# A change to a kernel

A Trainium2 kernel in raw Bass. Each change is traced through the code before it is run; then its result is given, and at the end why.

## The inputs

From the reference program:

~~~python
D_MODEL = 1024
BATCH = 1
SEQ = 512
DEPTH = 1
CHUNK = 64
Q_BLOCK = 128
MLA_HEADS = 8
MLA_NOPE = 64
MLA_ROPE = 32
MLA_V = 64
MLA_Q_RANK = 384
MLA_KV_RANK = 256
ROPE_THETA = 10000.0
RWKV_HEADS = 8
RWKV_HEAD = 64
RWKV_WIDTH = RWKV_HEADS * RWKV_HEAD
DECAY_RANK = 64
AAA_RANK = 64
GATE_RANK = 128
GN_EPS = 64e-5
N_GROUPS = 4
EXPERTS_PER_GROUP = 8
N_EXPERTS = N_GROUPS * EXPERTS_PER_GROUP
TOP_K_IN_GROUP = 2
EXPERT_FF = 256
RMS_EPS = 1e-6
N_BRANCHES = 2
NEG_INF = -1e30
MLA_IN = MLA_Q_RANK + MLA_KV_RANK + MLA_ROPE
RWKV_IN = 3 * RWKV_WIDTH + DECAY_RANK + AAA_RANK + GATE_RANK
GATE_IN = N_BRANCHES * D_MODEL
IN_WIDTH = MLA_IN + RWKV_IN + GATE_IN
IN_SPLITS = (MLA_Q_RANK, MLA_Q_RANK + MLA_KV_RANK, MLA_IN, MLA_IN + RWKV_IN)
RWKV_SPLITS = (RWKV_WIDTH, 2 * RWKV_WIDTH, 3 * RWKV_WIDTH, 3 * RWKV_WIDTH + DECAY_RANK, 3 * RWKV_WIDTH + DECAY_RANK + AAA_RANK)
kernel_name = 'hybrid_mla_rwkv7_hmoe_block'
~~~

The reference program's inputs, by name, type and shape:

~~~text
x: float32 [1, 512, 1024]
c: float32 [1, 1024]
positions: int32 [1, 512]
w_ada: float32 [1, 1024, 6144]
b_ada: float32 [1, 6144]
g_pre_mix: float32 [1, 1024]
g_post_mix: float32 [1, 1024]
g_pre_ffn: float32 [1, 1024]
g_post_ffn: float32 [1, 1024]
w_in: float32 [1, 1024, 4512]
g_cq: float32 [1, 384]
w_uq: float32 [1, 384, 768]
g_ckv: float32 [1, 256]
w_ukv: float32 [1, 256, 1024]
w_o_mla: float32 [1, 512, 1024]
mu_shift: float32 [1, 1792]
w_decay_up: float32 [1, 64, 512]
decay_bias: float32 [1, 512]
w_a_up: float32 [1, 64, 512]
a_bias: float32 [1, 512]
w_g_up: float32 [1, 128, 512]
k_k: float32 [1, 512]
k_a: float32 [1, 512]
r_k: float32 [1, 8, 64]
lnx_w: float32 [1, 512]
lnx_b: float32 [1, 512]
w_o_rwkv: float32 [1, 512, 1024]
w_out: float32 [1, 1024, 1024]
w_router_group: float32 [1, 1024, 4]
b_router_group: float32 [1, 4]
w_router_expert: float32 [1, 1024, 32]
b_router_expert: float32 [1, 32]
w_exp_gate: float32 [1, 32, 1024, 256]
w_exp_up: float32 [1, 32, 1024, 256]
w_exp_down: float32 [1, 32, 256, 1024]
~~~

## The kernel

This version passes the check below. Parts that the changes do not touch are left out, as marked.

~~~python
import math
from contextlib import ExitStack
import numpy as np
import concourse.bass as bass
from concourse import mybir
F32 = mybir.dt.float32
I32 = mybir.dt.int32
ALU = mybir.AluOpType
ACT = mybir.ActivationFunctionType
AX = mybir.AxisListType
P = 128
S = 512
D = 1024
NT = S // P
ND = D // P
HEADS = 8
NOPE, ROPE, VD = 64, 32, 64
QR, KVR = 384, 256
RW = 512
NJ = RW // P
ZR = 3 * RW + 64 + 64 + 128
NZ = ZR // P
C_CKV, C_KR, C_ZR = QR, QR + KVR, QR + KVR + ROPE
C_GATE = C_ZR + ZR
NE, NG, EG, FF = 32, 4, 8, 256
ATT_SCALE = 1.0 / math.sqrt(NOPE + ROPE)
RMS_EPS, GN_EPS = 1e-6, 64e-5
DECAY = -math.exp(-0.5)
CH = 128
NC = S // CH
LEVELS = 7
NEG = -1e30
ROPE_THETA = 10000.0
ROUND = 1.5 * 2.0 ** 23
TWO_PI = 2 * math.pi
ROWS = {}
# ... lines 37 to 42 left out
NROWS = _at
def two_pi_parts():
    def short(x, bits):
        m, e = math.frexp(x)
        return math.ldexp(round(m * 2 ** bits) / 2 ** bits, e)
    a = short(TWO_PI, 11)
    b = short(TWO_PI - a, 11)
    return a, b, float(np.float32(TWO_PI - a - b))
def job_list():
    jobs = ["par", "ada0", "ada1", "ada2", "ada3"]
    jobs += [f"xT{j}" for j in range(ND)]
    jobs += ["cq0", "cq1", "cq2", "cqss", "ckv0", "ckv1", "ckvss", "kr", "krs"]
    jobs += ["ada4"]
    jobs += [f"z{j}" for j in range(0, 4)] + ["ada5"]
    jobs += [f"z{j}" for j in range(4, 8)] + ["ada6"]
    jobs += [f"z{j}" for j in range(8, 12)] + ["ada7"]
    jobs += ["z12", "z13"]
    for t in range(2):
        jobs += [f"qr{t}", f"qs{t}"]
    jobs += [f"qn{j}" for j in range(4)] + [f"kn{j}" for j in range(4)] + [f"v{i}" for i in range(NT)]
    jobs += [f"ada{c}" for c in range(8, 12)]
    units = [(h, q) for h in range(HEADS) for q in range(NT)]
    for u in range(len(units) + 2):
        if u < len(units):
            jobs.append("s%d_%d" % units[u])
        if u >= 2:
            h, q = units[u - 2]
            jobs.append(f"t{h}_{q}")
            if q == NT - 1:
                jobs.append(f"o{h}")
    jobs += [f"uw{j}" for j in range(NJ)] + [f"ua{j}" for j in range(NJ)] + [f"ug{j}" for j in range(NJ)]
    jobs += [f"kss{j}" for j in range(NJ)] + [f"bon{j}" for j in range(NJ)]
    for c in range(NC):
        for g in range(2):
            jobs += [f"mr{c}_{g}_{b}" for b in range(2)]
            jobs += [f"nr{c}_{g}_{b}" for b in range(2)]
        jobs += [f"tok{c}_{n}" for n in range(3)]
        jobs += [f"x{c}_{g}" for g in range(2)]
        for l in range(1, LEVELS):
            jobs += [f"p{c}_{l}_{g}" for g in range(2)]
            if l < LEVELS - 1:
                jobs += [f"dx{c}_{l}_{g}" for g in range(2)]
            jobs += [f"dt{c}_{l}_{g}" for g in range(2)]
        jobs += [f"rhs{c}_{g}" for g in range(2)] + [f"sa{c}"] + [f"y{c}_{g}" for g in range(2)]
        if c < NC - 1:
            jobs += [f"st{c}"]
    jobs += [f"gm{j}" for j in range(NJ)] + [f"gv{j}" for j in range(NJ)]
    for hf in range(2):
        for k in ("ga", "gb", "om", "or"):
            jobs += [f"{k}{hf}_{j}" for j in range(4)]
    jobs += [f"yo{i}_{n}" for i in range(NT) for n in range(2)]
    jobs += [f"hT{j}" for j in range(ND)]
    jobs += [f"lg{i}" for i in range(NT)]
    return jobs
def layer(nc, I, out):
    JOBS = {n: i for i, n in enumerate(job_list())}
    TP1, TP2, TP3 = two_pi_parts()
    with ExitStack() as ctx:
        arena = ctx.enter_context(nc.sbuf_tensor("arena", [P, 206 * 256], F32))
        ps = ctx.enter_context(nc.psum_tensor("ps", [P, 8, 512], F32))
        def at(kb, *shape):
            n = 1
            for s in shape:
                n *= s
            v = arena[:, int(kb * 256):int(kb * 256) + n]
            if len(shape) == 1:
                return v
            names = [chr(97 + i) for i in range(len(shape))]
            return v.rearrange(f"p ({' '.join(names)}) -> p {' '.join(names)}", **dict(zip(names, shape)))
        sems = {}
        def sem(name):
            if name not in sems:
                sems[name] = ctx.enter_context(nc.semaphore(name))
            return sems[name]
        psum_full = [sem(f"psum_full{b}") for b in range(8)]
        psum_free = [sem(f"psum_free{b}") for b in range(8)]
        SLOT, NSLOT = 16, 3
        HT = at(48, ND, S)
        X = at(64, NT, D)
        SQ = at(64, 5, S)
        Q, K, V = at(64, HEADS, S), at(80, HEADS, S), at(96, NT, RW)
        CQ, CKV, KR, KRS = at(104, 3, S), at(110, 2, S), at(114, S), at(116, S)
        OT = at(118, NJ, S)
        ZS = at(126, NZ, S)
        RAW = at(154, 4, S + 1)
        PROWS = at(104, P)
        IDXP, IDXF, IDXX = (at(k, P).bitcast(I32) for k in (104.5, 105, 105.5))
        POSI = at(106, S).bitcast(I32)
        ACC = at(163, 2, S)
        TR = at(167, 5, S)
        SWK = at(180, 8, 32)
        COS, SIN = at(181, S), at(183, S)
        PR, PT = at(163, 3, S), at(169, 2, NT, S)
        AR = at(64, NJ, NC, 2, CH)
        CUM = KT = at(80, NJ, S)
        RESET = BT = at(88, NJ, S)
        G, SW, AA = at(96, NJ, S), at(104, NJ, S), at(154, NJ, S)
        T1, KK = at(163, NJ, S), at(171, NJ, S)
        RZ, KZ, VZ = ZS[:, 0:4], ZS[:, 4:8], ZS[:, 8:12]
        XI, XT, SA = at(104, HEADS, CH), at(108, HEADS, CH), at(112, HEADS, VD)
        BTOK, KTOK, VTOK, ST = at(114, RW), at(116, RW), at(150, RW), at(152, NJ, VD)
        TOK = [BTOK, KTOK, VTOK]
        MOFF = at(154, 2, HEADS, CH)
        MR, NR = at(163, HEADS, 2 * CH), at(171, HEADS, 2 * CH)
        P1, RHS = at(179, HEADS, CH), at(183, HEADS, VD)
        BONUS, YT = RZ, KZ
        GA, GB, MIX = at(163, 4, S), at(171, 4, S), at(80, ND, S)
        XN2, YACC, JUNK = at(126, NT, D), at(142, NT, D), at(104, D)
        ACTT, SIL, TUP = at(80, 2, 2, S), at(88, 2, 2, S), at(108, S)
        IDENT, XU, MASKS, MASK2 = at(185, P), at(185.5, P), at(186, LEVELS, P), at(189.5, 2, P)
        BO, BOM, ONES, PAR = at(190.5, P), at(191, P), at(191.5, P), at(192, P)
        GROW = at(192.5, 2, D)
        COLS = at(200.5, 160)
        MODA1, MODB1, MODA2, MODB2 = (COLS[:, 8 * i:8 * i + 8] for i in range(4))
        OMKA, SS2, RS2, SIGN = COLS[:, 32:36], COLS[:, 36:40], COLS[:, 40:44], COLS[:, 44:45]
        SSY, SS4 = COLS[:, 48:56], COLS[:, 56:60]
        SILC, SS, RSTD = COLS[:, 64:72], COLS[:, 72:76], COLS[:, 76:80]
        RSUM, RINV = COLS[:, 96:128], COLS[:, 128:160]
        WR = at(201.25, ND, 36)
        MX, NMX = at(202.5, 32), at(202.75, 32)
        MID, FDEC = at(203, NJ, NC), at(203.25, NJ, NC)
        COMB = at(203.5, NT, NE)
        BR = at(204, 36)
        LOGITS = at(163, NT, 36)
        GHOT, GEXP = at(164, NT, NG), at(164.25, NT, NG)
        EIN, ETMP, HOT1, HOT2 = (at(164.5 + 0.25 * k, NT, EG) for k in range(4))
        GMX, PSEL, EMX1, EMX2, E21, W1, TMX, DUM = (at(165.5 + 0.0625 * k, NT) for k in range(8))
        RANKW, CB = at(166, 8), at(166.25, 2, NT)
        EW = [(at(24 * s, ND, FF), at(24 * s + 8, ND, FF), at(24 * s + 16, 2, D)) for s in range(2)]
        def par(v, j=None):
            a, k = ROWS[v]
            return PAR[:, a:a + k] if j is None else PAR[:, a + j:a + j + 1]
        def wsrc(w, c0, n, k=ND):
            return w[:, c0:c0 + n].rearrange("(k p) n -> p k n", p=P)
        W = {n: I[n][0] for n in ("w_ada", "w_in", "w_uq", "w_ukv", "w_o_mla", "w_o_rwkv", "w_out")}
# ... lines 178 to 187 left out
        for hf in range(2):
# ... lines 189 to 193 left out
        SEQ = {n: i for i, (n, _, _) in enumerate(items)}
        NPARTS = {"uq": 12, "ukv": 4, "ups": 3, "oo0": 2, "oo1": 2}
# ... lines 196 to 204 left out
        def wbuf(name, *shape):
            return at(SLOT * (SEQ[name] % NSLOT), *shape)
        def wait_weights(eng, name):
            i = SEQ[name]
            eng.wait_ge(sem(f"w_landed{i % NSLOT}"), landed[i])
        def full(eng, job):
            n = JOBS[job]
            eng.wait_ge(psum_full[n % 8], n // 8 + 1)
        def bank_of(job):
            return JOBS[job] % 8
        def bank(job):
            return ps[:, JOBS[job] % 8, :]
        block = ctx.enter_context(nc.Block())
        LAST_JOB = {"cq": "cq2", "kv": "krs", "r": "z3", "k": "z7", "vv": "z11", "wag": "z13", "uq": "qn3",
                    "ukv": "v3", "ups": "ug3", "ga0": "ga0_3", "ga1": "ga1_3", "gb0": "gb0_3", "gb1": "gb1_3",
                    "oo0": "or0_3", "oo1": "or1_3", "wo0": "yo3_0", "wo1": "yo3_1"}
        UNITS = [(h, q) for h in range(HEADS) for q in range(NT)]
        BASE = [sum(1 for n in JOBS.values() if n % 8 == b) for b in range(8)]
        N0 = len(JOBS)
        def MOE_SEQ(n):
            return sum(1 for m in range(N0, n) if m % 8 == n % 8)
        def drained(eng, job):
            n = JOBS[job]
            eng.wait_ge(psum_free[n % 8], n // 8 + 1)
        def flat(name):
            v = I[name]
            return v.rearrange("a h c -> a (h c)") if len(v.shape) == 3 else v
        @block.sync
        def _(sp):
            for name, (a, k) in ROWS.items():
                sp.dma_start(PROWS[a:a + k, :], flat(name).rearrange("a (k p) -> (a k) p", p=P)).then_inc(sem("rows_landed"), 16)
            sp.dma_start(POSI, I["positions"].partition_broadcast(P).rearrange("p a s -> p (a s)")).then_inc(sem("pos_landed"), 16)
            sp.dma_start(X, I["x"][0].rearrange("(i p) d -> p i d", p=P)).then_inc(sem("x_landed"), 16)
            for i, (name, who, src) in enumerate(items):
# ... lines 239 to 270 left out
                if name == "ada3":
                    sp.dma_start(GROW[:, 0, :], I["g_post_mix"].partition_broadcast(P).rearrange("p a s -> p (a s)")).then_inc(sem("grow_landed"), 16)
                    sp.dma_start(GROW[:, 1, :], I["g_post_ffn"].partition_broadcast(P).rearrange("p a s -> p (a s)")).then_inc(sem("grow_landed"), 16)
                    sp.dma_start(WR[:, :, 0:NG], wsrc(I["w_router_group"][0], 0, NG)).then_inc(sem("wr_landed"), 16)
                    sp.dma_start(WR[:, :, NG:], wsrc(I["w_router_expert"][0], 0, NE)).then_inc(sem("wr_landed"), 16)
                    sp.dma_start(BR[0:1, 0:NG], I["b_router_group"]).then_inc(sem("wr_landed"), 16)
                    sp.dma_start(BR[0:1, NG:], I["b_router_expert"]).then_inc(sem("wr_landed"), 16)
            full(sp, f"y{NC - 1}_1")
            sp.dma_start(X, I["x"][0].rearrange("(i p) d -> p i d", p=P)).then_inc(sem("x_landed"), 16)
            full(sp, "yo3_1")
            with sp.Fori(0, NE // 2) as i:
                for s in range(2):
                    last = N0 + 12 * s + 11
                    sp.wait_ge(psum_full[last % 8], BASE[last % 8] + 3 * i + MOE_SEQ(last) - 2)
                    e = i * 2 + s
                    ew = sem(f"expert_landed{s}")
                    sp.dma_start(EW[s][0], I["w_exp_gate"][0, bass.ds(e, 1)].rearrange("a (k p) n -> p (a k) n", p=P)).then_inc(ew, 16)
                    sp.dma_start(EW[s][1], I["w_exp_up"][0, bass.ds(e, 1)].rearrange("a (k p) n -> p (a k) n", p=P)).then_inc(ew, 16)
                    sp.dma_start(EW[s][2], I["w_exp_down"][0, bass.ds(e, 1)].rearrange("a (k p) n -> p (a k) n", p=P)).then_inc(ew, 16)
            for i in range(NT):
                sp.wait_ge(sem("out_ready"), i + 1)
                sp.dma_start(out[0, i * P:(i + 1) * P, :], X[:, i, :]).then_inc(sem("out_stored"), 16)
            sp.wait_ge(sem("out_stored"), 16 * NT)
        @block.gpsimd
        def _(pool):
            step = [0]
            def link(ins):
                step[0] += 1
                ins.then_inc(sem("pool_step"), 1)
                pool.wait_ge(sem("pool_step"), step[0])
            nc.gpsimd.iota(IDXP, [[0, P]], base=0, channel_multiplier=1).then_inc(sem("iota"), 1)
            pool.wait_ge(sem("iota"), 1)
            nc.gpsimd.iota(IDXF, [[1, P]], base=0, channel_multiplier=0).then_inc(sem("iota"), 1)
            pool.wait_ge(sem("iota"), 2)
            nc.gpsimd.memset(ONES, 1.0).then_inc(sem("ones"), 1)
            pool.wait_ge(sem("ones"), 1)
            link(nc.gpsimd.memset(RAW[:, :, 0:1], 0.0))
            wait_weights(pool, "kv")
            kv = wbuf("kv", ND, 288)
            link(nc.gpsimd.tensor_copy(SWK[:, :, 0:16], kv[:, :, 272:288]))
            nc.gpsimd.tensor_copy(SWK[:, :, 16:32], kv[:, :, 256:272]).then_inc(sem("swk"), 1)
            pool.wait_ge(sem("swk"), 1)
            full(pool, "z0")
            link(nc.gpsimd.memset(Q[96:100], 1.0))
            link(nc.gpsimd.affine_select(out=Q[96:100], in_=Q[96:100], compare_op=ALU.is_ge, fill=0.0, base=0,
                                        pattern=[[0, HEADS], [1, S]], channel_multiplier=-P))
            link(nc.gpsimd.affine_select(out=Q[96:100], in_=Q[96:100], compare_op=ALU.is_ge, fill=0.0, base=63,
                                        pattern=[[0, HEADS], [-1, S]], channel_multiplier=P))
            link(nc.gpsimd.memset(K[96:100], NEG))
            link(nc.gpsimd.affine_select(out=K[96:100], in_=K[96:100], compare_op=ALU.is_ge, fill=0.0, base=-64,
                                        pattern=[[0, HEADS], [1, S]], channel_multiplier=-P))
            nc.gpsimd.affine_select(out=K[96:100], in_=K[96:100], compare_op=ALU.is_ge, fill=0.0, base=127, pattern=[[0, HEADS], [-1, S]], channel_multiplier=P).then_inc(sem("chunk_mask"), 1)
            pool.wait_ge(sem("chunk_mask"), 1)
            pool.wait_ge(sem("k_rope0"), 1)
            nc.gpsimd.tensor_copy(K[64:96, 1:HEADS, :], K[64:96, 0:1, :].to_broadcast([32, HEADS - 1, S])).then_inc(sem("k_rope"), 1)
            pool.wait_ge(sem("k_rope"), 1)
            for c in range(NC):
                if c > 0:
                    full(pool, f"sa{c - 1}")
                for g in range(2):
                    drained(pool, f"mr{c}_{g}_0")
                    drained(pool, f"mr{c}_{g}_1")
                    mt = MR[:, 4 * g:4 * g + 4, 0:CH]
                    xt = XT[:, 4 * g:4 * g + 4, :]
                    link(nc.gpsimd.tensor_tensor(xt, mt, MASKS[:, 0:1, :].to_broadcast([P, 4, CH]), ALU.mult))
                    nc.gpsimd.tensor_tensor(xt, xt, IDENT.unsqueeze(1).to_broadcast([P, 4, CH]), ALU.add).then_inc(sem("xt_start"), 1)
                    pool.wait_ge(sem("xt_start"), 2 * c + g + 1)
                for l in range(1, LEVELS):
                    for g in range(2):
                        if l > 2:
                            full(pool, f"p{c}_{l - 2}_{g}")
                        nc.gpsimd.tensor_tensor(MOFF[:, l % 2, 4 * g:4 * g + 4, :], MR[:, 4 * g:4 * g + 4, 0:CH], MASKS[:, l:l + 1, :].to_broadcast([P, 4, CH]), ALU.mult).then_inc(sem("moff"), 1)
                        pool.wait_ge(sem("moff"), 2 * ((LEVELS - 1) * c + l - 1) + g + 1)
        @block.tensor
        def _(pe):
            T = nc.tensor
            state = {"n": 0}
            def fill(job):
                n = JOBS[job]
                assert n == state["n"], (job, n, state["n"])
                state["n"] += 1
                if n >= 8:
                    pe.wait_ge(psum_free[n % 8], n // 8)
                return ps[:, n % 8, :]
            def project(job, lhs, rhs, n_k, o=None):
                b = fill(job)
                o = b if o is None else o(b)
                for k in range(n_k):
                    mm = T.matmul(o, lhs(k), rhs(k), start=(k == 0), stop=(k == n_k - 1))
                mm.then_inc(psum_full[bank_of(job)], 1)
# ... lines 361 to 374 left out
            pe.wait_ge(sem("rows_landed"), 16 * len(ROWS))
# ... lines 376 to 502 left out
                def stage(job, g, lhs, rhs):
                    b = fill(job)
                    for j in range(4):
                        mm = T.matmul(b[:, j * P:(j + 1) * P], lhs[:, 4 * g + j, :], rhs[:, 4 * g + j, :], start=True, stop=True)
                    mm.then_inc(psum_full[bank_of(job)], 1)
                for l in range(1, LEVELS):
                    for g in range(2):
                        pe.wait_ge(sem("moff"), 2 * ((LEVELS - 1) * c + l - 1) + g + 1)
# ... lines 511 to 597 left out
            pe.wait_ge(sem("xn2"), 4)
# ... lines 599 to 606 left out
            for i in range(NT):
# ... lines 608 to 610 left out
                mm = T.matmul(b[:, 0:36], ONES[0:1, :], BR[0:1, :], start=False, stop=True)
                mm.then_inc(psum_full[bank_of(f"lg{i}")], 1)
            with pe.Fori(0, NE // 2) as it:
                for s in range(2):
                    pe.wait_ge(sem(f"expert_landed{s}"), 48 * it + 48)
                    for m in range(12):
                        n = N0 + 12 * s + m
                        pe.wait_ge(psum_free[n % 8], BASE[n % 8] + 3 * it + MOE_SEQ(n))
                        b = ps[:, n % 8, :]
                        if m < 4:
                            w, t = EW[s][m // 2], m % 2
                            for k in range(ND):
                                mm = T.matmul(b, w[:, k, t * P:(t + 1) * P], HT[:, k, :], start=(k == 0), stop=(k == ND - 1))
                        else:
                            i, hf = (m - 4) // 2, (m - 4) % 2
                            if m == 4:
                                pe.wait_ge(sem("act_ready"), 4 * it + 2 * s + 2)
                            for k in range(2):
                                mm = T.matmul(b, ACTT[:, s, k, i * P:(i + 1) * P], EW[s][2][:, k, hf * 512:(hf + 1) * 512],
                                              start=(k == 0), stop=(k == 1))
                        mm.then_inc(psum_full[n % 8], 1)
        @block.scalar
        def _(act):
            step = [0]
            def link(ins):
                step[0] += 1
                ins.then_inc(sem("act_step"), 1)
                act.wait_ge(sem("act_step"), step[0])
            A = nc.scalar.activation
# ... lines 640 to 812 left out
            act.wait_ge(sem("emax"), 1)
            A(E21, E21, ACT.Exp).then_inc(sem("eexp"), 1)
            act.wait_ge(sem("eexp"), 1)
            with act.Fori(0, NE // 2) as it:
                for s in range(2):
                    for m in range(2):
                        n = N0 + 12 * s + m
                        act.wait_ge(psum_full[n % 8], BASE[n % 8] + 3 * it + MOE_SEQ(n) + 1)
                        A(SIL[:, s, m, :], ps[:, n % 8, :], ACT.Silu).then_inc(psum_free[n % 8], 1)
            act.wait_ge(sem("y_fin"), 1)
            for i in range(NT):
                link(A(JUNK, YACC[:, i, :], ACT.Square, accum_out=SS[:, i:i + 1]))
            nc.scalar.copy(SS, SS).then_inc(sem("fin_ss"), 1)
            act.wait_ge(sem("fin_ss"), 1)
            act.wait_ge(sem("fin_var"), 1)
            A(SS, SS, ACT.Sqrt).then_inc(sem("fin_sqrt"), 1)
            act.wait_ge(sem("fin_sqrt"), 1)
        @block.vector
        def _(dve):
            step = [0]
            def link(ins):
                step[0] += 1
                ins.then_inc(sem("dve_step"), 1)
                dve.wait_ge(sem("dve_step"), step[0])
            v = nc.vector
            dve.wait_ge(sem("iota"), 2)
# ... lines 839 to 957 left out
            def shift(j):
                drained(dve, f"z{j}")
                raw = RAW[:, j % 4, :]
                link(v.tensor_tensor(ZS[:, j, :], raw[:, 0:S], raw[:, 1:], ALU.subtract))
                v.scalar_tensor_tensor(ZS[:, j, :], ZS[:, j, :], par("mu_shift", j), raw[:, 1:], ALU.mult, ALU.add).then_inc(sem("zs"), 1)
                dve.wait_ge(sem("zs"), j + 1)
# ... lines 964 to 1161 left out
                v.tensor_scalar(XN2[:, i, :], X[:, i, :], RS2[:, i:i + 1], None, ALU.mult).then_inc(sem("xn2"), 1)
                dve.wait_ge(sem("xn2"), i + 1)
# ... lines 1164 to 1203 left out
            link(v.tensor_tensor(HOT1, HOT1, W1.unsqueeze(2).to_broadcast([P, NT, EG]), ALU.mult))
            link(v.tensor_tensor(HOT2, HOT2, E21.unsqueeze(2).to_broadcast([P, NT, EG]), ALU.mult))
            link(v.tensor_tensor(HOT1, HOT1, HOT2, ALU.add))
            for g in range(NG):
                link(v.tensor_tensor(COMB[:, :, g * EG:(g + 1) * EG], HOT1, GHOT[:, :, g:g + 1].to_broadcast([P, NT, EG]), ALU.mult))
            link(v.memset(YACC, 0.0))
            with dve.Fori(0, NE // 2) as it:
                for s in range(2):
                    cb = CB[:, s]
                    v.tensor_copy(cb, COMB[:, :, bass.ds(it * 2 + s, 1)].rearrange("p i o -> p (i o)")).then_inc(sem("comb_step"), 1)
                    for m in range(2, 12):
                        n = N0 + 12 * s + m
                        dve.wait_ge(psum_full[n % 8], BASE[n % 8] + 3 * it + MOE_SEQ(n) + 1)
                        b = ps[:, n % 8, :]
                        if m < 4:
                            g = n - 2
                            dve.wait_ge(psum_free[g % 8], BASE[g % 8] + 3 * it + MOE_SEQ(g) + 1)
                            v.tensor_tensor(ACTT[:, s, m - 2, :], b, SIL[:, s, m - 2, :], ALU.mult).then_inc(sem("act_ready"), 1)
                            dve.wait_ge(sem("act_ready"), 4 * it + 2 * s + m - 1)
                            v.tensor_copy(DUM, DUM).then_inc(psum_free[n % 8], 1)
                        else:
                            i, hf = (m - 4) // 2, (m - 4) % 2
                            y = YACC[:, i, hf * 512:(hf + 1) * 512]
                            if m == 4:
                                dve.wait_ge(sem("comb_step"), 2 * it + s + 1)
                            v.scalar_tensor_tensor(y, b, cb[:, i:i + 1], y, ALU.mult, ALU.add).then_inc(psum_free[n % 8], 1)
            v.tensor_copy(DUM, DUM).then_inc(sem("y_fin"), 1)
            dve.wait_ge(sem("y_fin"), 1)
            dve.wait_ge(sem("fin_ss"), 1)
            v.tensor_scalar(SS, SS, 1.0 / D, RMS_EPS, ALU.mult, ALU.add).then_inc(sem("fin_var"), 1)
            dve.wait_ge(sem("fin_var"), 1)
            dve.wait_ge(sem("fin_sqrt"), 1)
            link(v.reciprocal(SS, SS))
            for i in range(NT):
                link(v.scalar_tensor_tensor(YACC[:, i, :], YACC[:, i, :], SS[:, i:i + 1], GROW[:, 1, :], ALU.mult, ALU.mult))
                v.tensor_tensor(X[:, i, :], X[:, i, :], YACC[:, i, :], ALU.add).then_inc(sem("out_ready"), 1)
                dve.wait_ge(sem("out_ready"), i + 1)
_INS = ['x', 'c', 'positions', 'w_ada', 'b_ada', 'g_pre_mix', 'g_post_mix', 'g_pre_ffn', 'g_post_ffn',
        'w_in', 'g_cq', 'w_uq', 'g_ckv', 'w_ukv', 'w_o_mla', 'mu_shift', 'w_decay_up', 'decay_bias',
# ... lines 1243 to 1245 left out
def kernel(**inputs):
# ... lines 1247 to 1252 left out
    for name in _INS:
        a = _np.ascontiguousarray(inputs[name])
        arrays[f"in_{name}"] = a
        aps[name] = nc.dram_tensor(f"in_{name}", a.shape, _mybir.dt.from_np(a.dtype), kind="ExternalInput").ap()
    freq = _np.tile((ROPE_THETA ** (-_np.arange(0, ROPE, 2) / ROPE)).astype(_np.float32), 128 // (ROPE // 2))[None, :]
    arrays["rope_inv_freq"] = freq
    aps["inv_freq"] = nc.dram_tensor("rope_inv_freq", freq.shape, _mybir.dt.float32, kind="ExternalInput").ap()
    out = nc.dram_tensor("out_0", (1, S, D), _mybir.dt.float32, kind="ExternalOutput").ap()
# ... lines 1261 to 1264 left out
~~~

## The check

Each version is built for the chip and then run in the instruction-level simulator with its race detector on. The run must end, and the outputs must be finite and agree with the reference within bounds. A version can fail by a data race, a semaphore race, a deadlock, NaN or inf, wrong values, a read of memory that it has not written, or a refusal by the build. The simulator fills memory that was never written with NaN and refuses most reads of bytes that still belong to an earlier tile. The race detector takes semaphore waits and drains, with what follows from them, as order. Queue order serves between TensorE's matmuls and transposes, except in the row-tile case below; on another engine it does not order a compute instruction's write after an earlier compute instruction's read, whatever the distance. It also counts as data races, when nothing orders them, two engines on one PSUM bank and 32-partition quadrant, reads included; two matmuls from different row tiles of one tiling mode into one bank and quadrant; and two Pool instructions in which different Q7 cores both read or both write the same 16 partitions, the cores being counted from each operand's start partition. A wait on an engine's compute instruction covers its earlier compute instructions. Most reads of SBUF or PSUM bytes last written under another tensor's name are refused, padding included.

## Change 1, to the kernel above

~~~diff
--- before.py
+++ after.py
@@ -5,6 +5,7 @@
 from concourse import mybir
 F32 = mybir.dt.float32
 I32 = mybir.dt.int32
+U32 = mybir.dt.uint32
 ALU = mybir.AluOpType
 ACT = mybir.ActivationFunctionType
 AX = mybir.AxisListType
@@ -29,6 +30,10 @@
 CH = 128
 NC = S // CH
 LEVELS = 7
+CAP = 128
+XBLK = (2 * S - 1) // CAP
+NBLK = NE + XBLK
+FAR = 1 << 20
 NEG = -1e30
 ROPE_THETA = 10000.0
 ROUND = 1.5 * 2.0 ** 23
@@ -92,13 +97,16 @@
             jobs += [f"{k}{hf}_{j}" for j in range(4)]
     jobs += [f"yo{i}_{n}" for i in range(NT) for n in range(2)]
     jobs += [f"hT{j}" for j in range(ND)]
-    jobs += [f"lg{i}" for i in range(NT)]
+    jobs += [f"lg{i}" for i in range(NT)] + ["rank"]
     return jobs
 def layer(nc, I, out):
     JOBS = {n: i for i, n in enumerate(job_list())}
     TP1, TP2, TP3 = two_pi_parts()
     with ExitStack() as ctx:
         arena = ctx.enter_context(nc.sbuf_tensor("arena", [P, 206 * 256], F32))
+        XD = nc.dram_tensor("normed_tokens", [S, D], F32).ap()
+        YD = nc.dram_tensor("expert_rows", [2 * S, D], F32).ap()
+        TABD = nc.dram_tensor("block_table", [P * NBLK, 4], I32).ap()
         ps = ctx.enter_context(nc.psum_tensor("ps", [P, 8, 512], F32))
         def at(kb, *shape):
             n = 1
@@ -147,8 +155,13 @@
         P1, RHS = at(179, HEADS, CH), at(183, HEADS, VD)
         BONUS, YT = RZ, KZ
         GA, GB, MIX = at(163, 4, S), at(171, 4, S), at(80, ND, S)
-        XN2, YACC, JUNK = at(126, NT, D), at(142, NT, D), at(104, D)
-        ACTT, SIL, TUP = at(80, 2, 2, S), at(88, 2, 2, S), at(108, S)
+        XN2, YS, JUNK = at(126, NT, D), at(126, NT, D), at(104, D)
+        TUP = at(108, S)
+        XG, HG, YB = at(48, 3, D), at(104, 3, ND, P), at(142, 3, D)
+        SIL, ACTB, ACTT = at(154, 3, FF), at(157, 3, FF), at(160, 3, 2, P)
+        EW = [(at(k, ND, 2, FF), at(k + 16, 2, D)) for k in (0, 24, 80)]
+        GU_BANK = (2, 3, 7)
+        YL = at(0, NT, 2, D)
         IDENT, XU, MASKS, MASK2 = at(185, P), at(185.5, P), at(186, LEVELS, P), at(189.5, 2, P)
         BO, BOM, ONES, PAR = at(190.5, P), at(191, P), at(191.5, P), at(192, P)
         GROW = at(192.5, 2, D)
@@ -167,8 +180,19 @@
         GHOT, GEXP = at(164, NT, NG), at(164.25, NT, NG)
         EIN, ETMP, HOT1, HOT2 = (at(164.5 + 0.25 * k, NT, EG) for k in range(4))
         GMX, PSEL, EMX1, EMX2, E21, W1, TMX, DUM = (at(165.5 + 0.0625 * k, NT) for k in range(8))
-        RANKW, CB = at(166, 8), at(166.25, 2, NT)
-        EW = [(at(24 * s, ND, FF), at(24 * s + 8, ND, FF), at(24 * s + 16, 2, D)) for s in range(2)]
+        RANKW = at(166, 8)
+        SEL = at(170, 3, NT, NE)
+        RANK, CNT = at(171.5, NT, NE), at(172, NE)
+        EXTRA, INCL, EIDX, STMP = at(172.25, NE), at(172.5, NE), at(172.75, NE), at(173, NT, NE)
+        RK, EK, XK, QK, QT = (at(173.5 + 0.03125 * k, NT) for k in range(5))
+        OVT, OVS, BIDX = at(174, XBLK, NE), at(182, XBLK), at(182.25, XBLK)
+        OVE, OVN = at(182.5, XBLK).bitcast(I32), at(182.75, 1).bitcast(I32)
+        TOK4, EIDI, BIDI = at(183, NT).bitcast(I32), at(183.25, NE).bitcast(I32), at(183.5, XBLK).bitcast(I32)
+        REC = at(184, 2, NT, 4).bitcast(I32)
+        ROWI = at(184.25, 2, NT).bitcast(I32)
+        GI, SR = at(184.375, 3, 4).bitcast(I32), at(184.5, 3, 4).bitcast(I32)
+        TAB = at(166.25, NBLK, 4).bitcast(I32)
+        DEFT = at(179, NBLK, 4).bitcast(I32)
         def par(v, j=None):
             a, k = ROWS[v]
             return PAR[:, a:a + k] if j is None else PAR[:, a + j:a + j + 1]
@@ -220,9 +244,6 @@
                     "oo0": "or0_3", "oo1": "or1_3", "wo0": "yo3_0", "wo1": "yo3_1"}
         UNITS = [(h, q) for h in range(HEADS) for q in range(NT)]
         BASE = [sum(1 for n in JOBS.values() if n % 8 == b) for b in range(8)]
-        N0 = len(JOBS)
-        def MOE_SEQ(n):
-            return sum(1 for m in range(N0, n) if m % 8 == n % 8)
         def drained(eng, job):
             n = JOBS[job]
             eng.wait_ge(psum_free[n % 8], n // 8 + 1)
@@ -277,16 +298,39 @@
                     sp.dma_start(BR[0:1, NG:], I["b_router_expert"]).then_inc(sem("wr_landed"), 16)
             full(sp, f"y{NC - 1}_1")
             sp.dma_start(X, I["x"][0].rearrange("(i p) d -> p i d", p=P)).then_inc(sem("x_landed"), 16)
+            def load_expert(e, s, landed_sem):
+                g, d = EW[s]
+                for n, w in enumerate(("w_exp_gate", "w_exp_up")):
+                    sp.dma_start(g[:, :, n, :], I[w][0, bass.ds(e, 1)].rearrange("a (k p) n -> p (a k) n", p=P)).then_inc(sem(landed_sem), 16)
+                sp.dma_start(d, I["w_exp_down"][0, bass.ds(e, 1)].rearrange("a (k p) n -> p (a k) n", p=P)).then_inc(sem(landed_sem), 16)
             full(sp, "yo3_1")
-            with sp.Fori(0, NE // 2) as i:
-                for s in range(2):
-                    last = N0 + 12 * s + 11
-                    sp.wait_ge(psum_full[last % 8], BASE[last % 8] + 3 * i + MOE_SEQ(last) - 2)
-                    e = i * 2 + s
-                    ew = sem(f"expert_landed{s}")
-                    sp.dma_start(EW[s][0], I["w_exp_gate"][0, bass.ds(e, 1)].rearrange("a (k p) n -> p (a k) n", p=P)).then_inc(ew, 16)
-                    sp.dma_start(EW[s][1], I["w_exp_up"][0, bass.ds(e, 1)].rearrange("a (k p) n -> p (a k) n", p=P)).then_inc(ew, 16)
-                    sp.dma_start(EW[s][2], I["w_exp_down"][0, bass.ds(e, 1)].rearrange("a (k p) n -> p (a k) n", p=P)).then_inc(ew, 16)
+            for b in range(3):
+                load_expert(b, b, f"expert_landed{b}")
+            sp.wait_ge(sem("table_default"), 1)
+            sp.dma_start(TABD.rearrange("(p b) c -> p b c", p=P), DEFT).then_inc(sem("table_cleared"), 16)
+            for i in range(NT):
+                sp.wait_ge(sem("xn2"), i + 1)
+                sp.dma_start(XD[i * P:(i + 1) * P, :], XN2[:, i, :]).then_inc(sem("xn_stored"), 16)
+            sp.wait_ge(sem("table_filled"), 16 * 2 * NT)
+            sp.dma_start(TAB, TABD.rearrange("(p b) c -> p b c", p=P)).then_inc(sem("table_landed"), 16)
+            with sp.Fori(0, 9) as i:
+                for j in range(3):
+                    b = i * 3 + 3 + j
+                    sp.wait_ge(sem("dn_full"), b * 2 - 4)
+                    load_expert(b, j, f"expert_landed{j}")
+            for b in (30, 31):
+                sp.wait_ge(sem("dn_full"), 2 * b - 4)
+                load_expert(b, b % 3, f"expert_landed{b % 3}")
+            sp.wait_ge(sem("overflow_known"), 1)
+            more = sp.value_load(OVN[0:1, 0:1], min_val=0, max_val=XBLK)
+            with sp.If(more > 0):
+                with sp.Fori(0, XBLK) as i:
+                    sp.wait_ge(sem("dn_full"), i * 2 + 2 * NE)
+                    e = sp.value_load(OVE[0:1, bass.ds(i, 1)], min_val=0, max_val=NE - 1)
+                    load_expert(e, 0, "more_expert_landed")
+            sp.wait_ge(sem("rows_stored"), 1)
+            for i in range(NT):
+                sp.dma_start(YL[:, i, :, :], YD[2 * P * i:2 * P * (i + 1), :].rearrange("(p c) d -> p c d", c=2)).then_inc(sem(f"rows_landed{i}"), 16)
             for i in range(NT):
                 sp.wait_ge(sem("out_ready"), i + 1)
                 sp.dma_start(out[0, i * P:(i + 1) * P, :], X[:, i, :]).then_inc(sem("out_stored"), 16)
@@ -341,6 +385,67 @@
                             full(pool, f"p{c}_{l - 2}_{g}")
                         nc.gpsimd.tensor_tensor(MOFF[:, l % 2, 4 * g:4 * g + 4, :], MR[:, 4 * g:4 * g + 4, 0:CH], MASKS[:, l:l + 1, :].to_broadcast([P, 4, CH]), ALU.mult).then_inc(sem("moff"), 1)
                         pool.wait_ge(sem("moff"), 2 * ((LEVELS - 1) * c + l - 1) + g + 1)
+            full(pool, "hT0")
+            nc.gpsimd.iota(TOK4, [[P, NT]], base=0, channel_multiplier=1).then_inc(sem("route_iota"), 1)
+            nc.gpsimd.iota(EIDI, [[1, NE]], base=0, channel_multiplier=0).then_inc(sem("route_iota"), 1)
+            nc.gpsimd.iota(BIDI, [[1, XBLK]], base=0, channel_multiplier=0).then_inc(sem("route_iota"), 1)
+            nc.gpsimd.iota(DEFT, [[4, NBLK], [1, 4]], base=FAR, channel_multiplier=4 * NBLK).then_inc(sem("table_default"), 1)
+            for i in range(NT):
+                full(pool, f"lg{i}")
+            link(nc.gpsimd.memset(XG, 0.0))
+            pool.wait_ge(sem("records"), 1)
+            pool.wait_ge(sem("table_cleared"), 16)
+            for k in range(2):
+                for i in range(NT):
+                    nc.gpsimd.indirect_dma_start(TABD, bass.IndirectOffsetOnAxis(ap=ROWI[:, k, i:i + 1].bitcast(U32), axis=0),
+                                                 REC[:, k, i, :], None).then_inc(sem("table_filled"), 16)
+            pool.wait_ge(sem("table_landed"), 16)
+            pool.wait_ge(sem("xn_stored"), 16 * NT)
+            def gather(b, s, landed_sem):
+                link_to(nc.gpsimd.tensor_copy(GI[:, s, :], TAB[:, b, :]), "gi", b)
+                nc.gpsimd.indirect_dma_start(XG[:, s, :], None, XD, bass.IndirectOffsetOnAxis(ap=GI[:, s, 0:1].bitcast(U32), axis=0),
+                                             bounds_check=S - 1, oob_is_err=False).then_inc(sem(landed_sem), 16)
+            def record(b, s):
+                link_to(nc.gpsimd.tensor_copy(SR[:, s, :], TAB[:, b, :]), "sr_ready", b)
+            def link_to(ins, name, b):
+                ins.then_inc(sem(name), 1)
+                pool.wait_ge(sem(name), b + 1)
+            def scatter(b, s, stored_sem):
+                for n in range(2):
+                    pool.wait_ge(sem(f"dn_free{n}"), b + 1)
+                nc.gpsimd.indirect_dma_start(YD, bass.IndirectOffsetOnAxis(ap=SR[:, s, 1:2].bitcast(U32), axis=0), YB[:, s, :], None,
+                                             bounds_check=2 * S - 1, oob_is_err=False).then_inc(sem(stored_sem), 16)
+            for b in range(3):
+                gather(b, b, f"xg_landed{b}")
+            record(0, 0)
+            for b in (1, 2):
+                pool.wait_ge(sem("xp_full"), 2 * b)
+                gather(b + 2, (b + 2) % 3, f"xg_landed{(b + 2) % 3}")
+                record(b, b)
+                scatter(b - 1, b - 1, f"yb_stored{b - 1}")
+            for b in range(3, 30):
+                pool.wait_ge(sem("xp_full"), 2 * b)
+                gather(b + 2, (b + 2) % 3, f"xg_landed{(b + 2) % 3}")
+                pool.wait_ge(sem(f"yb_stored{b % 3}"), 16 * (b // 3))
+                record(b, b % 3)
+                scatter(b - 1, (b - 1) % 3, f"yb_stored{(b - 1) % 3}")
+            for b in (30, 31):
+                pool.wait_ge(sem(f"yb_stored{b % 3}"), 160)
+                record(b, b % 3)
+                scatter(b - 1, (b - 1) % 3, f"yb_stored{(b - 1) % 3}")
+            scatter(31, 1, "yb_stored1")
+            for s, n in enumerate((11, 11, 10)):
+                pool.wait_ge(sem(f"yb_stored{s}"), 16 * n)
+            more = pool.value_load(OVN[0:1, 0:1], min_val=0, max_val=XBLK)
+            with pool.If(more > 0):
+                for i in range(XBLK):
+                    b = NE + i
+                    pool.wait_ge(sem("xp_full"), 2 * b)
+                    gather(b, 0, "more_landed")
+                    record(b, 0)
+                    scatter(b, 0, "more_stored")
+                    pool.wait_ge(sem("more_stored"), 16 * i + 16)
+            nc.gpsimd.tensor_copy(GI[:, 0, 3:4], GI[:, 0, 2:3]).then_inc(sem("rows_stored"), 1)
         @block.tensor
         def _(pe):
             T = nc.tensor
@@ -610,25 +715,86 @@
                     T.matmul(b[:, 0:36], HT[:, k, i * P:(i + 1) * P], WR[:, k, :], start=(k == 0), stop=False)
                 mm = T.matmul(b[:, 0:36], ONES[0:1, :], BR[0:1, :], start=False, stop=True)
                 mm.then_inc(psum_full[bank_of(f"lg{i}")], 1)
-            with pe.Fori(0, NE // 2) as it:
-                for s in range(2):
-                    pe.wait_ge(sem(f"expert_landed{s}"), 48 * it + 48)
-                    for m in range(12):
-                        n = N0 + 12 * s + m
-                        pe.wait_ge(psum_free[n % 8], BASE[n % 8] + 3 * it + MOE_SEQ(n))
-                        b = ps[:, n % 8, :]
-                        if m < 4:
-                            w, t = EW[s][m // 2], m % 2
-                            for k in range(ND):
-                                mm = T.matmul(b, w[:, k, t * P:(t + 1) * P], HT[:, k, :], start=(k == 0), stop=(k == ND - 1))
-                        else:
-                            i, hf = (m - 4) // 2, (m - 4) % 2
-                            if m == 4:
-                                pe.wait_ge(sem("act_ready"), 4 * it + 2 * s + 2)
-                            for k in range(2):
-                                mm = T.matmul(b, ACTT[:, s, k, i * P:(i + 1) * P], EW[s][2][:, k, hf * 512:(hf + 1) * 512],
-                                              start=(k == 0), stop=(k == 1))
-                        mm.then_inc(psum_full[n % 8], 1)
+            b = fill("rank")
+            pe.wait_ge(sem("sel"), 1)
+            for i in range(NT):
+                for m in range(i + 1):
+                    T.matmul(b[:, i * NE:(i + 1) * NE], ONES if m < i else MASK2[:, 0, :], SEL[:, 2, m, :], start=(m == 0), stop=(m == i))
+            for m in range(NT):
+                mm = T.matmul(b[:, NT * NE:(NT + 1) * NE], ONES, SEL[:, 2, m, :], start=(m == 0), stop=(m == NT - 1))
+            mm.then_inc(psum_full[bank_of("rank")], 1)
+            for n in range(8):
+                pe.wait_ge(psum_free[n], BASE[n])
+            def xp(b, s, first=False):
+                for n in range(2):
+                    if not first:
+                        pe.wait_ge(sem("xp_free"), b * 2 + n - 1)
+                    for k in range(4):
+                        mm = T.transpose(ps[:, n, k * P:(k + 1) * P], XG[:, s, (4 * n + k) * P:(4 * n + k + 1) * P], IDENT)
+                    mm.then_inc(sem("xp_full"), 1)
+            def gu(b, s):
+                pe.wait_ge(sem("xp_free"), b * 2 + 2)
+                for k in range(ND):
+                    mm = T.matmul(ps[:, GU_BANK[s], :], HG[:, s, k, :], EW[s][0][:, k].rearrange("p a n -> p (a n)"),
+                                  start=(k == 0), stop=(k == ND - 1))
+                mm.then_inc(sem("gu_full"), 1)
+            def at_(b, s):
+                pe.wait_ge(sem("act_ready"), b + 1)
+                for k in range(2):
+                    mm = T.transpose(ps[:, 4, k * P:(k + 1) * P], ACTB[:, s, k * P:(k + 1) * P], IDENT)
+                mm.then_inc(sem("at_full"), 1)
+            def dn(b, s, first=False):
+                pe.wait_ge(sem("at_free"), b + 1)
+                for n in range(2):
+                    if not first:
+                        pe.wait_ge(sem(f"dn_free{n}"), b)
+                    for k in range(2):
+                        mm = T.matmul(ps[:, 5 + n, :], ACTT[:, s, k, :], EW[s][1][:, k, n * 512:(n + 1) * 512],
+                                      start=(k == 0), stop=(k == 1))
+                    mm.then_inc(sem("dn_full"), 1)
+            pe.wait_ge(sem("xg_landed0"), 16)
+            xp(0, 0, True)
+            pe.wait_ge(sem("expert_landed0"), 48)
+            gu(0, 0)
+            pe.wait_ge(sem("xg_landed1"), 16)
+            xp(1, 1)
+            pe.wait_ge(sem("expert_landed1"), 48)
+            gu(1, 1)
+            at_(0, 0)
+            pe.wait_ge(sem("xg_landed2"), 16)
+            xp(2, 2)
+            dn(0, 0, True)
+            with pe.Fori(0, 9) as i:
+                for j in range(3):
+                    b, s = i * 3 + 2 + j, (2 + j) % 3
+                    pe.wait_ge(sem(f"expert_landed{s}"), (i + (2 + j) // 3) * 48 + 48)
+                    gu(b, s)
+                    at_(b - 1, (s + 2) % 3)
+                    pe.wait_ge(sem(f"xg_landed{j}"), i * 16 + 32)
+                    xp(b + 1, j)
+                    dn(b - 1, (s + 2) % 3)
+            for b in (29, 30, 31):
+                s = b % 3
+                pe.wait_ge(sem(f"expert_landed{s}"), 48 * (b // 3 + 1))
+                gu(b, s)
+                at_(b - 1, (b - 1) % 3)
+                if b < 31:
+                    pe.wait_ge(sem(f"xg_landed{(b + 1) % 3}"), 16 * ((b + 1) // 3 + 1))
+                    xp(b + 1, (b + 1) % 3)
+                dn(b - 1, (b - 1) % 3)
+            at_(31, 1)
+            dn(31, 1)
+            pe.wait_ge(sem("overflow_known"), 1)
+            more = pe.value_load(OVN[0:1, 0:1], min_val=0, max_val=XBLK)
+            with pe.If(more > 0):
+                with pe.Fori(0, XBLK) as i:
+                    b = i + NE
+                    pe.wait_ge(sem("more_landed"), i * 16 + 16)
+                    xp(b, 0)
+                    pe.wait_ge(sem("more_expert_landed"), i * 48 + 48)
+                    gu(b, 0)
+                    at_(b, 0)
+                    dn(b, 0)
         @block.scalar
         def _(act):
             step = [0]
@@ -813,20 +979,47 @@
             act.wait_ge(sem("emax"), 1)
             A(E21, E21, ACT.Exp).then_inc(sem("eexp"), 1)
             act.wait_ge(sem("eexp"), 1)
-            with act.Fori(0, NE // 2) as it:
-                for s in range(2):
-                    for m in range(2):
-                        n = N0 + 12 * s + m
-                        act.wait_ge(psum_full[n % 8], BASE[n % 8] + 3 * it + MOE_SEQ(n) + 1)
-                        A(SIL[:, s, m, :], ps[:, n % 8, :], ACT.Silu).then_inc(psum_free[n % 8], 1)
-            act.wait_ge(sem("y_fin"), 1)
-            for i in range(NT):
-                link(A(JUNK, YACC[:, i, :], ACT.Square, accum_out=SS[:, i:i + 1]))
+            def silu(b, s):
+                act.wait_ge(sem("gu_full"), b + 1)
+                A(SIL[:, s, :], ps[:, GU_BANK[s], 0:FF], ACT.Silu).then_inc(sem("sil_ready"), 1)
+            def take_x(b, s):
+                for n in range(2):
+                    act.wait_ge(sem("xp_full"), b * 2 + n + 1)
+                    for k in range(4 * n, 4 * n + 4):
+                        ins = A(HG[:, s, k, :], ps[:, n, (k % 4) * P:(k % 4 + 1) * P], ACT.Identity, bias=MODB2[:, k:k + 1],
+                                scale=MODA2[:, k:k + 1])
+                    ins.then_inc(sem("xp_free"), 1)
+            def take_y(b, s):
+                act.wait_ge(sem("dn_full"), b * 2 + 2)
+                act.wait_ge(sem("sr_ready"), b + 1)
+                A(YB[:, s, 512:], ps[:, 6, :], ACT.Copy, scale=SR[:, s, 2:3].bitcast(F32)).then_inc(sem("dn_free1"), 1)
+            take_x(0, 0)
+            silu(0, 0)
+            take_x(1, 1)
+            with act.Fori(0, 10) as i:
+                for j in range(3):
+                    b, s = i * 3 + 1 + j, (1 + j) % 3
+                    silu(b, s)
+                    take_x(b + 1, (s + 1) % 3)
+                    take_y(b - 1, j)
+            silu(31, 1)
+            take_y(30, 0)
+            take_y(31, 1)
+            act.wait_ge(sem("overflow_known"), 1)
+            more = act.value_load(OVN[0:1, 0:1], min_val=0, max_val=XBLK)
+            with act.If(more > 0):
+                with act.Fori(0, XBLK) as i:
+                    b = i + NE
+                    take_x(b, 0)
+                    silu(b, 0)
+                    take_y(b, 0)
+            for i in range(NT):
+                act.wait_ge(sem("y_fin"), i + 1)
+                link(A(JUNK, YS[:, i, :], ACT.Square, accum_out=SS[:, i:i + 1]))
             nc.scalar.copy(SS, SS).then_inc(sem("fin_ss"), 1)
             act.wait_ge(sem("fin_ss"), 1)
             act.wait_ge(sem("fin_var"), 1)
             A(SS, SS, ACT.Sqrt).then_inc(sem("fin_sqrt"), 1)
-            act.wait_ge(sem("fin_sqrt"), 1)
         @block.vector
         def _(dve):
             step = [0]
@@ -1201,42 +1394,92 @@
             link(v.reciprocal(W1, W1))
             link(v.tensor_tensor(W1, W1, PSEL, ALU.mult))
             link(v.tensor_tensor(E21, E21, W1, ALU.mult))
-            link(v.tensor_tensor(HOT1, HOT1, W1.unsqueeze(2).to_broadcast([P, NT, EG]), ALU.mult))
-            link(v.tensor_tensor(HOT2, HOT2, E21.unsqueeze(2).to_broadcast([P, NT, EG]), ALU.mult))
-            link(v.tensor_tensor(HOT1, HOT1, HOT2, ALU.add))
-            for g in range(NG):
-                link(v.tensor_tensor(COMB[:, :, g * EG:(g + 1) * EG], HOT1, GHOT[:, :, g:g + 1].to_broadcast([P, NT, EG]), ALU.mult))
-            link(v.memset(YACC, 0.0))
-            with dve.Fori(0, NE // 2) as it:
-                for s in range(2):
-                    cb = CB[:, s]
-                    v.tensor_copy(cb, COMB[:, :, bass.ds(it * 2 + s, 1)].rearrange("p i o -> p (i o)")).then_inc(sem("comb_step"), 1)
-                    for m in range(2, 12):
-                        n = N0 + 12 * s + m
-                        dve.wait_ge(psum_full[n % 8], BASE[n % 8] + 3 * it + MOE_SEQ(n) + 1)
-                        b = ps[:, n % 8, :]
-                        if m < 4:
-                            g = n - 2
-                            dve.wait_ge(psum_free[g % 8], BASE[g % 8] + 3 * it + MOE_SEQ(g) + 1)
-                            v.tensor_tensor(ACTT[:, s, m - 2, :], b, SIL[:, s, m - 2, :], ALU.mult).then_inc(sem("act_ready"), 1)
-                            dve.wait_ge(sem("act_ready"), 4 * it + 2 * s + m - 1)
-                            v.tensor_copy(DUM, DUM).then_inc(psum_free[n % 8], 1)
-                        else:
-                            i, hf = (m - 4) // 2, (m - 4) % 2
-                            y = YACC[:, i, hf * 512:(hf + 1) * 512]
-                            if m == 4:
-                                dve.wait_ge(sem("comb_step"), 2 * it + s + 1)
-                            v.scalar_tensor_tensor(y, b, cb[:, i:i + 1], y, ALU.mult, ALU.add).then_inc(psum_free[n % 8], 1)
-            v.tensor_copy(DUM, DUM).then_inc(sem("y_fin"), 1)
-            dve.wait_ge(sem("y_fin"), 1)
+            dve.wait_ge(sem("route_iota"), 3)
+            link(v.tensor_copy(EIDX, EIDI))
+            link(v.tensor_copy(BIDX, BIDI))
+            for k, hot in enumerate((HOT1, HOT2)):
+                for g in range(NG):
+                    link(v.tensor_tensor(SEL[:, k, :, g * EG:(g + 1) * EG], hot, GHOT[:, :, g:g + 1].to_broadcast([P, NT, EG]), ALU.mult))
+            v.tensor_tensor(SEL[:, 2], SEL[:, 0], SEL[:, 1], ALU.add).then_inc(sem("sel"), 1)
+            full(dve, "rank")
+            link(v.tensor_copy(RANK.rearrange("p i e -> p (i e)"), bank("rank")[:, 0:NT * NE]))
+            v.tensor_copy(CNT, bank("rank")[:, NT * NE:(NT + 1) * NE]).then_inc(psum_free[bank_of("rank")], 1)
+            drained(dve, "rank")
+            def steps(out_, x, tmp, most):
+                link(v.tensor_scalar(out_, x, CAP - 0.5, None, ALU.is_gt))
+                for m in range(2, most // CAP + 1):
+                    link(v.tensor_scalar(tmp, x, m * CAP - 0.5, None, ALU.is_gt))
+                    link(v.tensor_tensor(out_, out_, tmp, ALU.add))
+            link(v.tensor_scalar(CNT, CNT, 1.0, None, ALU.subtract))
+            steps(EXTRA, CNT, STMP[:, 0, :], S - 1)
+            link(v.tensor_scalar(STMP[:, 0, :], EXTRA, 0.0, 1.0, ALU.mult, ALU.add))
+            link(v.tensor_tensor_scan(INCL, STMP[:, 0, :], EXTRA, 0.0, ALU.mult, ALU.add))
+            link(v.tensor_tensor(EXTRA, INCL, EXTRA, ALU.subtract))
+            link(v.tensor_tensor(OVT, INCL.unsqueeze(1).to_broadcast([P, XBLK, NE]), BIDX.unsqueeze(2).to_broadcast([P, XBLK, NE]), ALU.is_le))
+            link(v.tensor_reduce(OVS, OVT, AX.X, ALU.add))
+            link(v.tensor_scalar(OVS, OVS, NE - 1.0, None, ALU.min))
+            link(v.tensor_copy(OVE, OVS))
+            v.tensor_copy(OVN, INCL[:, NE - 1:NE]).then_inc(sem("overflow_known"), 1)
+            link(v.memset(REC, 0))
+            for k, w in enumerate((W1, E21)):
+                for src, dst in ((RANK, RK), (EIDX.unsqueeze(1).to_broadcast([P, NT, NE]), EK),
+                                 (EXTRA.unsqueeze(1).to_broadcast([P, NT, NE]), XK)):
+                    link(v.tensor_tensor(STMP, SEL[:, k], src, ALU.mult))
+                    link(v.tensor_reduce(dst, STMP, AX.X, ALU.add))
+                steps(QK, RK, QT, S - 1)
+                link(v.scalar_tensor_tensor(RK, QK, -float(CAP), RK, ALU.mult, ALU.add))
+                link(v.tensor_scalar(XK, XK, NE - 1.0, None, ALU.add))
+                link(v.tensor_tensor(XK, XK, QK, ALU.add))
+                link(v.tensor_tensor(XK, XK, EK, ALU.subtract))
+                link(v.tensor_scalar(QK, QK, 1.0, None, ALU.min))
+                link(v.tensor_tensor(XK, XK, QK, ALU.mult))
+                link(v.tensor_tensor(XK, XK, EK, ALU.add))
+                link(v.scalar_tensor_tensor(RK, RK, float(NBLK), XK, ALU.mult, ALU.add))
+                link(v.tensor_copy(ROWI[:, k, :], RK))
+                link(v.tensor_copy(REC[:, k, :, 0], TOK4))
+                link(v.tensor_scalar(REC[:, k, :, 1], TOK4, 2.0, float(k), ALU.mult, ALU.add))
+                link(v.tensor_copy(REC[:, k, :, 2].bitcast(F32), w))
+            v.tensor_copy(DUM, XK).then_inc(sem("records"), 1)
+            def act_mul(b, s):
+                dve.wait_ge(sem("sil_ready"), b + 1)
+                v.tensor_tensor(ACTB[:, s, :], ps[:, GU_BANK[s], FF:], SIL[:, s, :], ALU.mult).then_inc(sem("act_ready"), 1)
+            def take_act(b, s):
+                dve.wait_ge(sem("at_full"), b + 1)
+                v.tensor_copy(ACTT[:, s].rearrange("p k t -> p (k t)"), ps[:, 4, 0:2 * P]).then_inc(sem("at_free"), 1)
+            def take_y(b, s):
+                dve.wait_ge(sem("dn_full"), b * 2 + 1)
+                dve.wait_ge(sem("sr_ready"), b + 1)
+                v.tensor_scalar(YB[:, s, 0:512], ps[:, 5, :], SR[:, s, 2:3].bitcast(F32), None, ALU.mult).then_inc(sem("dn_free0"), 1)
+            act_mul(0, 0)
+            with dve.Fori(0, 10) as i:
+                for j in range(3):
+                    b, s = i * 3 + 1 + j, (1 + j) % 3
+                    take_act(b - 1, j)
+                    act_mul(b, s)
+                    take_y(b - 1, j)
+            take_act(30, 0)
+            act_mul(31, 1)
+            take_y(30, 0)
+            take_act(31, 1)
+            take_y(31, 1)
+            more = dve.value_load(OVN[0:1, 0:1], min_val=0, max_val=XBLK)
+            with dve.If(more > 0):
+                with dve.Fori(0, XBLK) as i:
+                    b = i + NE
+                    act_mul(b, 0)
+                    take_act(b, 0)
+                    take_y(b, 0)
+            for i in range(NT):
+                dve.wait_ge(sem(f"rows_landed{i}"), 16)
+                v.tensor_tensor(YS[:, i, :], YL[:, i, 0, :], YL[:, i, 1, :], ALU.add).then_inc(sem("y_fin"), 1)
             dve.wait_ge(sem("fin_ss"), 1)
             v.tensor_scalar(SS, SS, 1.0 / D, RMS_EPS, ALU.mult, ALU.add).then_inc(sem("fin_var"), 1)
             dve.wait_ge(sem("fin_var"), 1)
             dve.wait_ge(sem("fin_sqrt"), 1)
             link(v.reciprocal(SS, SS))
             for i in range(NT):
-                link(v.scalar_tensor_tensor(YACC[:, i, :], YACC[:, i, :], SS[:, i:i + 1], GROW[:, 1, :], ALU.mult, ALU.mult))
-                v.tensor_tensor(X[:, i, :], X[:, i, :], YACC[:, i, :], ALU.add).then_inc(sem("out_ready"), 1)
+                link(v.scalar_tensor_tensor(YS[:, i, :], YS[:, i, :], SS[:, i:i + 1], GROW[:, 1, :], ALU.mult, ALU.mult))
+                v.tensor_tensor(X[:, i, :], X[:, i, :], YS[:, i, :], ALU.add).then_inc(sem("out_ready"), 1)
                 dve.wait_ge(sem("out_ready"), i + 1)
 _INS = ['x', 'c', 'positions', 'w_ada', 'b_ada', 'g_pre_mix', 'g_post_mix', 'g_pre_ffn', 'g_post_ffn',
         'w_in', 'g_cq', 'w_uq', 'g_ckv', 'w_ukv', 'w_o_mla', 'mu_shift', 'w_decay_up', 'decay_bias',
~~~

### Trace

1. Hunks, in order:
   - Constants: U32, CAP=128, XBLK=1023//128=7, NBLK=39, FAR=2^20. A job `rank` is appended.
   - DRAM tensors XD, YD and TABD.
   - The arena layout gains XG, HG, YB, YS, EW (3 slots), YL and routing tables; N0 and MOE_SEQ go.
   - SP: experts in three slots, XD store, table clear and load, overflow loads, YL loads.
   - Pool: iotas, table scatter, gathers, scatters.
   - PE: rank matmuls, then xp/gu/at/dn on banks 0,1 / 2,3,7 / 4 / 5,6.
   - ACT: take_x, silu, take_y. DVE: routing arithmetic, act_mul, take_act, take_y, final sum.

2. Space, in KiB. EW occupies 0..24, 24..48 and 80..104 (16+8 each). XG is 48..60, X 64..80, HG 104..116, YS/XN2 126..142, YB 142..154, SIL/ACTB/ACTT 154..163. TAB is 624 bytes from 166.25, ending before SEL at 170. SEL ends at 171.5, RANK at 172, STMP at 173.5, and the five small tiles are 32 bytes apart with 16 used. OVT ends at 174.875. DEFT 179..179.61 clears OVS at 182. REC is 128 bytes at 184, ROWI 184.25, GI 48 bytes at 184.375, SR 184.5, IDENT 185. No two simultaneously live tiles overlap.

3. Do new tiles land on bytes still in use? XG covers HT, whose last readers are the `lg` matmuls; Pool runs `full(pool, f"lg{i}")` for all i before `memset(XG, 0.0)`. EW[2] covers MIX, read by the `yo` matmuls, and SP waits `full(sp, "yo3_1")`. TOK4 and DEFT cover RHS and P1, dead before the `hT0` that Pool waits for. YL covers EW[0] and EW[1]; SP waits `rows_stored`, which follows all scatters and so all `dn`. YS covers XN2, read by the XD stores; Pool waited `xn_stored` 64 before any gather. The yo-drain lines are left out, so whether one still names YACC cannot be read there.

4. Rank matmuls. `fill("rank")` keeps job order and PE waits `sel` 1. Four groups of 32 columns and one for CNT share a bank, each opened with start=True. Does a later first_mm spoil an earlier group? The Trainium skill's PSUM page says it clears bits and not data over the bank; each earlier group is already complete, so no sum is lost. DVE copies both ranges and increments `psum_free`; PE then waits `psum_free[n]` ≥ BASE[n] on all eight banks, with BASE counting `rank`. The counts meet.

5. Routing. EXTRA is floor((count-1)/128) through thresholds 127.5, 255.5, 383.5. The scan over ones gives the inclusive sum, the subtraction the exclusive one. Rank 0..127 gives XK=EK; rank 130 gives QK=1, RK=2, XK=32+exclusive. ROWI = RK*39+XK matches `TABD.rearrange("(p b) c -> p b c")`. Seven overflow blocks suffice for 1024 assignments. OVS counts INCL ≤ b, the expert owning block b, capped at 31. MASK2's construction is not printed; a strict mask gives ranks from 0, and an inclusive one would still give unique slots with ranks 1 to count. Only a count that is a multiple of 128 could then pass its allotted blocks. The mask's use beside the strict in-chunk products suggests that plane 0 is strict.

6. Records carry token, 2*token+k, and the weight's bits. Pool copies them as int32 into SR. Does an fp32 path damage the weight? Bits near 1.06e9 would round to a multiple of 64, a relative change of about 4e-6 at most: small. Indices and FAR+156p+4b+c stay below 2^24 and remain exact. Default rows exceed S-1 and 2S-1, so both bounds checks skip them; XG was zeroed, so unused rows are finite. Each YD row 2*token+k is written exactly once, hence YL reads no unwritten row.

7. Table ordering. `table_default` precedes the DEFT store, and Pool waits `table_cleared` 16 and `records` 1. Eight scatters give 128 = 16*2*4, the whole in-flight sum, before SP loads TAB. Pool waits `table_landed`. No partial DMA count is relied on.

8. Gathers. Pool at b=1 waits xp_full 2 (xp(0) done), then gathers 3 into slot 0. At b=15 it waits 30, so xp(14) is done, and gathers 17 into slot 2, which 14 used. At b=29 it waits 58 and gathers 31. PE at i=0,j=0 waits xg_landed0 32 for xp(3); at i=8,j=2 it waits xg_landed2 160 for xp(29), the tenth load. GI reuse is covered because xp waited for that DMA.

9. Experts. SP loads b=3 after dn_full 2, meaning dn(0) complete; b=29 after 54, dn(26); b=31 after 58, dn(28). PE at i=0,j=0 uses b=2 with expert_landed2 48; at i=8,j=2, b=28 with expert_landed1 480, the tenth load of slot 1. Each semaphore carries one expert's three DMAs at a time.

10. PSUM. xp(b) bank 0 waits xp_free 2b-1 and bank 1 waits 2b, both previous reads done. gu(b) reuses the bank of b-3; at_(b-2) already waited act_ready b-1, and act_mul followed sil_ready, so ACT and DVE have finished and never read that bank together. Bank 4: dn(b-1) waits at_free b before at_(b). Banks 5 and 6 have separate readers and dn_free0/1 at b. No collision found.

11. SBUF reuse. HG[s] is rewritten by take_x(b) after xp_full(b), which follows gu(b-1). SIL and ACTB are rewritten after gu_full(b), following at_(b-2). ACTT waits at_full(b), following dn(b-1). YB and SR wait through sr_ready b+1: record(3) follows yb_stored0 16, record(30) 160, record(31) yb_stored1 160. Final counts 11, 11, 10 match the blocks in slots 0, 1, 2.

12. Can the loops lock? PE: xp0, gu0, xp1, gu1, at0, xp2, dn0. ACT: take_x0, silu0, take_x1, silu1, take_x2, take_y0. DVE: mul0, act0, mul1, y0. gu1 needs take_x1, at0 needs mul0, xp2 needs take_x1, dn0 needs act0; each is reachable, and record(0) was made before. In the middle, PE's xp(b+1) needs a gather issued at Pool's b-1, which needs xp(b-2) only. The tail take_act(30), mul31, y30, act31, y31 matches PE gu31, at30, dn30, at31, dn31.

13. Overflow branch. Every engine reads the same OVN; SP, PE and ACT wait `overflow_known`, Pool has `records`, and DVE has later links covering the copy. At i=0 Pool wants xp_full 64, SP dn_full 64, PE xp_free 63 and 64: all met. Each block's store is waited before the next gather. SP's next load waits dn_full 66. Skipping leaves no required increment missing.

14. Ending. y_fin runs 1..4, ACT squares each YS, and DVE waits fin_ss before scaling in place, so no read is overtaken. Dropping ACT's last fin_sqrt wait loses nothing, because DVE waits it. Operands: act_mul has one PSUM input, ACT.Copy takes a [P,1] fp32 SBUF scale, and no Pool or DMA operand is in PSUM.

15. Weighing: no certain fault. The riskiest new access is the YB rewrite against an outstanding scatter, closed by `pool.wait_ge(sem(f"yb_stored{b % 3}"), 16 * (b // 3))` ahead of record(b). Residual doubt lies in unprinted lines and in how the indirect DMAs are judged. The forecast is a pass.

Verdict before the run: it passes the check (chance of passing: 77 in 100).

### Result

The version passed the check.

## Why change 1 passed

A near version failed with a data race:

~~~text
RaceCondition: Single-core race (core 0)
WRITE(arena) without proper synchronization with prior op WRITE(arena) which is Pool instruction #83, but this WRITE is only synchronized with Pool instructions through #82.
Prior Instruction I-503 :  PL Iota wait:S[moff]>=48 out=[dt.int32@arena_set+46848:[[52736, 128], [1, 4]]] pattern=[[128, 4]] base=0 channel_multiplier=1  update:S[route_iota]++1
Current Instruction I-4766 : ACT TensorCopy wait:S[psum_full6]>=45 out=[dt.float32@arena_set+46848:[[52736, 128], [1, 256]]] in=[dt.float32@ps_set+3072:[[4096, 128], [1, 256]]]  update:S[psum_free6]++1
  Fi
~~~

From that version to this one:

~~~diff
--- before.py
+++ after.py
@@ -386,8 +386,8 @@
                         nc.gpsimd.tensor_tensor(MOFF[:, l % 2, 4 * g:4 * g + 4, :], MR[:, 4 * g:4 * g + 4, 0:CH], MASKS[:, l:l + 1, :].to_broadcast([P, 4, CH]), ALU.mult).then_inc(sem("moff"), 1)
                         pool.wait_ge(sem("moff"), 2 * ((LEVELS - 1) * c + l - 1) + g + 1)
+            full(pool, "hT0")
             nc.gpsimd.iota(TOK4, [[P, NT]], base=0, channel_multiplier=1).then_inc(sem("route_iota"), 1)
             nc.gpsimd.iota(EIDI, [[1, NE]], base=0, channel_multiplier=0).then_inc(sem("route_iota"), 1)
             nc.gpsimd.iota(BIDI, [[1, XBLK]], base=0, channel_multiplier=0).then_inc(sem("route_iota"), 1)
-            full(pool, "hT0")
             nc.gpsimd.iota(DEFT, [[4, NBLK], [1, 4]], base=FAR, channel_multiplier=4 * NBLK).then_inc(sem("table_default"), 1)
             for i in range(NT):
~~~

The new routing tiles reuse scratch bytes of the recurrence. `TOK4`, `EIDI` and `BIDI` start at 183, 183.25 and 183.5 KiB, inside `RHS` = `at(183, HEADS, VD)`, which spans 183 to 185. `full(pool, "hT0")` now stands before all three iotas. PE fills jobs in list order, and `hT0` comes after the `rhs` and `sa` jobs of the last chunk, so its completion implies that the `RHS` copies were written and consumed.

In the near version that wait stood after the three iotas. Its message shows the first one waiting only for `S[moff]>=48`, which is 2·6·4, the last mask product of chunk 3. Its output starts at 46848 = 183·256 elements. The other write, I-4766, is an ACT `TensorCopy` of 256 columns from bank 6 (3072 = 6·512) to the same address, half of `RHS`: likely the `rhs3_0` drain, whose line is left out. ACT was synchronized with Pool only through #82, the iota being #83, so nothing ordered the two writes. The deciding rule is the checker's, shown in the message: overlapping writes on two engines need a semaphore path. `DEFT` already stood behind the wait in both versions.

On a chip. No chip run of this version is shown, and a pass in the simulator leaves that open.

The trace in hindsight. The forecast was right. Step 3 decided it: "TOK4 and DEFT cover RHS and P1, dead before the hT0 that Pool waits for". It omits `EIDI` and `BIDI`, which the same wait covers.

Step 12 is false where it says the gather at Pool's b-1 "needs xp(b-2) only". Pool first passes `scatter(b-3)`, which waits `dn_free0` and `dn_free1` at b-2, and a `yb_stored` wait. PE issues dn(b-3) before xp(b+1), so no cycle forms.

Step 5 guessed at MASK2, and step 3 left the yo-drain open. The pass settles the yo-drain and, for the simulated inputs, the indirect DMAs. The routing alone does not show that MASK2's plane 0 is strict: by step 5 itself an inclusive mask would still give unique slots unless an expert's count is a multiple of 128. Whether those inputs took the overflow branch is not shown.

To carry over. When a change puts new tiles of one engine onto scratch bytes of an earlier phase, find the last access to those bytes on every engine and check that the wait proving it stands before the first new write, not only before a later one.
